# A change to a kernel

A Trainium2 kernel in Tile. Each change is traced through the code before it is run; then its result is given, and at the end why.

## The inputs

From the reference program:

~~~python
D_MODEL = 1024
BATCH = 1
SEQ = 512
DEPTH = 2
GRID_W = 64
CTX_LEN = 256
N_MOD = 6
NORM_EPS = 1e-6
SHORT_CONV = 3
RW_HEADS = 6
RW_HEAD_DIM = 64
RW_WIDTH = RW_HEADS * RW_HEAD_DIM
RW_DECAY_RANK = 64
RW_A_RANK = 64
RW_GATE_RANK = 128
RW_DECAY_SCALE = 0.6065306597
RW_GN_EPS = 64e-5
L2_EPS = 1e-12
MLA_HEADS = 6
MLA_Q_RANK = 256
MLA_KV_RANK = 128
MLA_NOPE_DIM = 64
MLA_ROPE_DIM = 32
MLA_V_DIM = 64
MLA_QK_DIM = MLA_NOPE_DIM + MLA_ROPE_DIM
MLA_WIDTH = MLA_HEADS * MLA_V_DIM
AXIS_ROPE_DIM = MLA_ROPE_DIM // 2
ROPE_THETA = 10000.0
Q_BLOCK = 128
HY_WIDTH = 256
HY_GROUPS = 4
HY_ORDER = 2
HY_POS_BANDS = 16
HY_POS_DIM = 1 + 2 * HY_POS_BANDS
HY_FILTER_HIDDEN = 64
HY_SHORT_DECAY_PCT = 0.3
HY_LONG_DECAY_PCT = 1.5
HY_DECAY_TARGET = 1e-2
PEER_HEADS = 8
PEER_N_KEYS = 128
PEER_N_EXPERTS = PEER_N_KEYS * PEER_N_KEYS
PEER_TOPK = 16
PEER_QUERY_DIM = 256
PEER_HALF = PEER_QUERY_DIM // 2
PEER_CHUNK = 128
MLA_PROJ = MLA_Q_RANK + MLA_KV_RANK + MLA_ROPE_DIM
~~~

The reference program's inputs, by name, type and shape:

~~~text
x: float32 [1, 512, 1024]
c: float32 [1, 1024]
ctx: float32 [1, 256, 1024]
c_ctx: float32 [1024]
mod_w: float32 [2, 1024, 6144]
mod_b: float32 [2, 6144]
mix_norm: float32 [2, 1024]
w_in: float32 [2, 1024, 2592]
w_out: float32 [2, 1024, 1024]
rw_conv: float32 [2, 3, 1408]
rw_decay_up: float32 [2, 2, 64, 384]
rw_decay0: float32 [2, 2, 384]
rw_a_up: float32 [2, 2, 64, 384]
rw_a0: float32 [2, 2, 384]
rw_gate_up: float32 [2, 128, 384]
rw_k_k: float32 [2, 384]
rw_k_a: float32 [2, 384]
rw_r_k: float32 [2, 384]
rw_gn_g: float32 [2, 384]
rw_gn_b: float32 [2, 384]
mla_q_norm: float32 [2, 256]
mla_w_uq: float32 [2, 256, 576]
mla_kv_norm: float32 [2, 128]
mla_w_ukv: float32 [2, 128, 768]
mla_q_gain: float32 [2, 96]
mla_k_gain: float32 [2, 96]
hy_conv: float32 [2, 3, 768]
hy_w1: float32 [2, 33, 64]
hy_b1: float32 [2, 64]
hy_freq1: float32 [2, 64]
hy_w2: float32 [2, 64, 64]
hy_b2: float32 [2, 64]
hy_freq2: float32 [2, 64]
hy_w3: float32 [2, 64, 1024]
hy_b3: float32 [2, 1024]
hy_bias: float32 [2, 2, 256]
ffn_norm: float32 [2, 1024]
peer_wq: float32 [2, 1024, 2048]
peer_keys: float32 [2, 8, 2, 128, 128]
peer_u: float32 [2, 16384, 1024]
peer_v: float32 [2, 16384, 1024]
~~~

## The kernel

This version passes the check below. Parts that the changes do not touch are left out, as marked.

~~~python
import itertools
import math
from contextlib import ExitStack
import numpy as np
import concourse.bass as bass
import concourse.tile as tile
from concourse import mybir
from concourse.masks import make_identity
F32 = mybir.dt.float32
F32R = mybir.dt.float32r
F16 = mybir.dt.float16
I32 = mybir.dt.int32
# ... lines 13 to 19 left out
TC, TL = 256, 512
TT = TC + TL
# ... lines 22 to 58 left out
def rope_consts():
    inv = 10000.0 ** (-np.arange(0, 16, 2, dtype=np.float64) / 16)
    t = np.arange(TL)
# ... lines 62 to 64 left out
    r = np.stack([np.broadcast_to(cs[:, :, None], (TL, 2, 2, 8)), np.stack([-sn, sn], 2)], 1)
# ... lines 66 to 85 left out
def layouts(i):
# ... lines 87 to 89 left out
    o["xT"] = cc(np.concatenate([a["ctx"][0], a["x"][0]], 0).T.reshape(8, 128, TT).transpose(1, 0, 2))
    o["cT"] = cc(np.stack([a["c_ctx"], a["c"][0]], -1).reshape(8, 128, 2).transpose(1, 0, 2))
    o["mod_w"] = a["mod_w"]
    o["mod_b"] = cc(a["mod_b"].reshape(2, 48, 128).transpose(0, 2, 1))
    o["norms"] = cc(np.stack([a["mix_norm"], a["ffn_norm"]], 1).reshape(2, 2, 8, 128).transpose(0, 3, 1, 2))
    w = a["w_in"]
    w = np.concatenate([w[:, :, :1408], w[:, :, 1824:], w[:, :, 1408:1824], np.zeros((2, D, 96), np.float32)], 2)
    o["w_in"] = cc(w.reshape(2, 8, 128, 21, 128).transpose(0, 3, 2, 1, 4))
    o["w_out"] = cc(a["w_out"].reshape(2, 8, 128, 8, 128).transpose(0, 3, 2, 1, 4))
    conv = np.concatenate([a["rw_conv"], a["hy_conv"]], 2)
    o["conv"] = cc(conv.reshape(2, 3, 17, 128).transpose(0, 3, 2, 1))
    o["updn"] = cc(np.concatenate([a["rw_decay_up"], a["rw_a_up"]], 2).transpose(0, 2, 1, 3))
    vec = np.stack([a["rw_decay0"][:, 0], a["rw_decay0"][:, 1], a["rw_a0"][:, 0], a["rw_a0"][:, 1],
                    a["rw_k_k"], a["rw_k_a"], a["rw_r_k"]], 1)
    o["rvec"] = cc(vec.reshape(2, 7, 3, 128).transpose(0, 3, 2, 1))
    o["gate_up"] = a["rw_gate_up"]
    gn = np.stack([a["rw_gn_g"], a["rw_gn_b"]], 1).reshape(2, 2, 3, 2, 64)
    o["gn"] = cc(gn.transpose(0, 3, 2, 1, 4).reshape(2, 2, 384))
    o["mlan"] = cc(np.concatenate([a["mla_q_norm"], a["mla_kv_norm"]], 1).reshape(2, 3, 128).transpose(0, 2, 1))
    o["w_uq"] = cc(a["mla_w_uq"].reshape(2, 2, 128, 576).transpose(0, 2, 1, 3))
    kv = a["mla_w_ukv"].reshape(2, 128, 6, 2, 64).transpose(0, 1, 3, 2, 4)
    o["w_ukv"] = cc(kv.reshape(2, 128, 768))
    o["qkg"] = cc(np.stack([a["mla_q_gain"], a["mla_k_gain"]], 1)[:, :, 64:].reshape(2, 64))
    o["qkc"] = cc(np.stack([a["mla_q_gain"], a["mla_k_gain"]], -1))
    o["hw1"], o["hw2"] = a["hy_w1"], a["hy_w2"]
    o["hvec"] = cc(np.stack([a["hy_b1"], a["hy_freq1"], a["hy_b2"], a["hy_freq2"]], -1))
    w3 = np.concatenate([a["hy_w3"], a["hy_b3"][:, None]], 1).reshape(2, 65, 2, 2, 2, 128)
    o["hw3"] = cc(w3.transpose(0, 4, 1, 3, 2, 5).reshape(2, 2, 65, 512))
    o["hbias"] = cc(a["hy_bias"].reshape(2, 2, 2, 128).transpose(0, 3, 1, 2))
    o["wq"] = cc(a["peer_wq"].reshape(2, 8, 128, 16, 128).transpose(0, 3, 2, 1, 4))
    o["keysT"] = cc(a["peer_keys"].reshape(2, 16, 128, 128).transpose(0, 3, 1, 2))
    for l in range(2):
        o[f"uv{l}"] = np.concatenate([a["peer_u"][l], a["peer_v"][l]], 1)
    o["uT"] = cc(a["peer_u"].reshape(2, 128, 128, 8, 128).transpose(0, 1, 4, 3, 2))
    for n, L in (("l", TL), ("c", TC)):
        o["fwd" + n], o["inv" + n], o["flt" + n], o["alt" + n] = dft_tables(L)
        o["z" + n], o["win" + n] = hyena_consts(L)
    o["rope"] = rope_consts()
    o["masks"] = mask_consts()
    o["iota"] = np.broadcast_to(np.arange(128, dtype=np.float32), (128, 128)).copy()
    return o
ORDER = [9, 3, 0, 6, 10, 4, 1, 7, 5, 2, 8] + list(range(11, 21))
RC1, RL1 = 0.05, 0.8
PB, RL, ML = 0.7, 0.5, 1.0
HL, HL1 = 1.0, 1.0
GP = 0.0
PV = lambda n: False
REST, GC = 45, 2.8
GS = 2.0 ** 14
SK = 44
# ... lines 140 to 146 stand in the diff
    def __getitem__(self, k):
        return self.tiles[k // self.per][:, k % self.per]
    def pair(self, g):
        k = 2 * g
        return self.tiles[k // self.per][:, k % self.per:k % self.per + 2]
class Picks:
    def __init__(self, k, li, tiles, xd, pk):
        self.k, self.nc, self.li, self.tiles, self.xd, self.pk = k, k.nc, li, tiles, xd, pk
        self.n, self.rows, self.used, self.pools, self.last = 128 * len(tiles), [], 0, [], None
        self.ad = k.dram.tile([len(tiles), 128, 1024], F32, name=f"ad{li}")
    def pool(self, pool, bufs):
        self.pools.append([pool, bufs, []])
    def left(self):
        return len(self.rows) < self.n
    def fetch(self, n):
        while len(self.rows) < min(n, self.n):
            pool, bufs, held = min(self.pools, key=lambda p: p[2][-p[1]] if len(p[2]) >= p[1] else -1)
            if len(held) >= bufs:
                self.use(held[-bufs] + 2)
            j, k = divmod(len(self.rows), 128)
            row = pool.tile([128, 2048], F32, name="row")
            self.nc.gpsimd.indirect_dma_start(out=row, out_offset=None, in_=self.k.io[f"uv{self.li}"],
                                              in_offset=bass.IndirectOffsetOnAxis(ap=self.tiles[j][0][:, k:k + 1], axis=0))
            held.append(len(self.rows))
            self.rows.append((row, pool))
    def use(self, n):
        nc = self.nc
        while self.used < min(n, len(self.rows)):
            j, k = divmod(self.used, 128)
            row, pool = self.rows[self.used]
            if k == 0:
                self.x = self.pk.tile([128, 1024], F32, name="xk")
                nc.sync.dma_start(self.x, self.xd[j])
                self.acc = self.pk.tile([128, 1024], F32, name="acc")
            act = pool.tile([128, 1], F32, name="act")
            nc.vector.scalar_tensor_tensor(row[:, 0:1024], row[:, 0:1024], 1.0, self.x, op0=OP.mult, op1=OP.mult, accum_out=act)
            self.used += 1
            self.finish()
            self.last = (j, k, row, act)
            if k == 127:
                self.finish()
                nc.sync.dma_start(self.ad[j], self.acc)
    def flush(self):
        self.use(self.n)
        self.finish()
    def finish(self):
        nc = self.nc
        if self.last:
            j, k, row, act = self.last
            nc.scalar.activation(act, act, AF.Gelu)
            nc.vector.tensor_tensor(act, act, self.tiles[j][1][:, k:k + 1], op=OP.mult)
            if k == 0:
                nc.vector.tensor_scalar(self.acc, row[:, 1024:], act, None, op0=OP.mult)
            else:
                nc.vector.scalar_tensor_tensor(self.acc, row[:, 1024:], act, self.acc, op0=OP.mult, op1=OP.add)
            self.last = None
class K:
    def __init__(self, tc, io, out, dbg=None):
        self.tc, self.nc, self.io, self.out, self.dbg = tc, tc.nc, io, out, dbg or {}
        self.ev = 0
        self.wcut, self.wload, self.wdeep = 8, None, 6
# ... lines 208 to 214 left out
    def pool(self, name, bufs=1, **k):
        return self.tc.tile_pool(name=name, bufs=bufs, **k)
# ... lines 217 to 224 left out
    def ps(self, tag, shape=(512,)):
        return self.psum.tile([128, *shape], F32, name=tag, tag=tag, bufs=1 if tag in ("tr", "hy") else 2)
# ... lines 227 to 239 left out
    def run(self):
        tc, nc, io = self.tc, self.nc, self.io
        with ExitStack() as es:
            P = lambda n, b=1, **k: es.enter_context(self.pool(n, b, **k))
# ... lines 244 to 275 left out
            self.x = [io["xT"][:, :, 0:TC], io["xT"][:, :, TC:TT]]
# ... lines 277 to 280 left out
    def weave(self, *tracks):
        q = [[float(t0), n, g, None] for n, (t0, g) in enumerate(tracks)]
        while q:
            ready = [t for t in q if t[3] is None or t[3]()]
            t = min(ready, key=lambda t: (t[0], t[1]))
            if t[3] is not None:
                t[3] = None
                t[0] = max(t[0], min(x[0] for x in q))
            r = next(t[2], self)
            if r is self:
                q.remove(t)
            elif callable(r):
                t[3] = r
            else:
                t[0] += r or 0.0
    def scaled(self, gen, f):
        for r in gen:
            yield r if callable(r) or r is None else r * f
# ... lines 299 to 319 left out
    def mods(self, li, side, bufs, hb):
        nc, io = self.nc, self.io
        m = self.modc[li] = self.keep.tile([128, 48, 2], F32, name=f"modc{li}")
        sc = self.nrm[li] = self.keep.tile([128, 2, 8, 2], F32, name=f"sc{li}")
        with self.pool("modp", side=side) as mp, self.pool("modw", 4, side=side) as mw:
            b = mp.tile([128, 48], F32, name="b")
            nc.sync.dma_start(b, io["mod_b"][li])
            nr = mp.tile([128, 2, 8], F32, name="nr")
            nc.sync.dma_start(nr, io["norms"][li])
            for g in range(12):
                p = self.ps("ch")
                for k in range(8):
                    w = mw.tile([128, 512], F32, name="w", bufs=bufs)
                    nc.sync.dma_start(w, io["mod_w"][li, 128 * k:128 * k + 128, g * 512:(g + 1) * 512])
                    wh = mw.tile([128, 512], F32R, name="wh", bufs=hb)
                    wl = mw.tile([128, 512], F32R, name="wl", bufs=hb)
                    nc.scalar.activation(wh, w, AF.Copy)
                    (nc.gpsimd if k % 4 == 3 else nc.vector).tensor_tensor(wl, w, wh.bitcast(F32), op=OP.subtract)
                    self.mm(p[0:4], self.sil[:, k], wh, k == 0, False)
                    self.mm(p[0:4], self.sil[:, k], wl, False, k == 7)
                row = mp.tile([4, 512], F32, name="row", bufs=2)
                nc.scalar.activation(row, p[0:4], AF.Copy)
                p = self.ps("ch")
                for k in range(4):
                    self.mm(p[:, 2 * k:2 * k + 2], row[:, k * 128:(k + 1) * 128], self.sel)
                nc.vector.tensor_tensor(m[:, 4 * g:4 * g + 4], p[:, 0:8].rearrange("p (m b) -> p m b", b=2),
                                        b[:, 4 * g:4 * g + 4, None].to_broadcast([128, 4, 2]), op=OP.add)
                if g in (3, 9):
                    f = g // 6
                    q = 8 * (3 * f + 1)
                    nc.vector.scalar_tensor_tensor(sc[:, f], m[:, q:q + 8, :], 1.0,
                                                   nr[:, f, :, None].to_broadcast([128, 8, 2]), op0=OP.add, op1=OP.mult)
                self.mark(("mod", li, g))
                yield 4
# ... lines 354 to 377 left out
    def open_layer(self, li, es, deep):
        nc = self.nc
        P = lambda n, b=1: es.enter_context(self.pool(n, b))
        self.par, lp, zp = P("par"), P("lay"), P("zl")
        self.lp = lp
        if li:
            self.load_par(li)
        self.S = lp.tile([128, 2, 3, 64], F32, name="S")
        nc.vector.memset(self.S, 0.0)
        self.kTc = lp.tile([97, 6, TC], F32, name="kTc")
        nc.gpsimd.memset(self.kTc[96:97], 1.0)
        self.Vc = lp.tile([128, 2, 3, 3, 64], F32, name="Vc")
        nc.gpsimd.memset(self.Vc[:, :, :, 1], 1.0)
        return zp.tile([128, 21, TL], F32, name="zl")
    def open_late(self, li):
        self.late = ExitStack()
        self.pk, self.gp = [self.late.enter_context(self.pool(n, k, side="right")) for n, k in (("pk", 1), ("gat", 4))]
        self.xs = Chunks(*[self.row().rearrange("p (k t) -> p k t", t=TL) for _ in range(2)])
        self.xc = None if li else Chunks(self.row().rearrange("p (k t) -> p k t", t=TC))
    def row(self):
        return self.gp.tile([128, 2048], F32, name="row")
    def open_rwkv(self, es):
        P = lambda n, b=1: es.enter_context(self.pool(n, b))
        z = P("rwz")
        self.nBz, self.Ktz = [z.tile([128, 8, 2, 64], F32, name=n) for n in ("nBz", "Ktz")]
        self.halves = [z.tile([128, 8, 2, 64], F16, name=n) for n in ("Ahz", "Alz", "Xz", "Dz")]
        for t in (self.nBz, self.Ktz, *self.halves):
            self.nc.gpsimd.memset(t, 0.0)
        self.rwd, self.rws = P("rwd"), P("rws", 2)
    def layer0(self):
        with ExitStack() as lay, ExitStack() as es:
            zc_pool = self.pool("zc", side="right")
            zc = zc_pool.__enter__().tile([128, 21, TC], F32, name="zc")
            zl = self.open_layer(0, lay, 1)
            ymc, yml = [[z[:, 11], z[:, 15], z[:, 12]] for z in (zc, zl)]
            mixc, mixl = [[z[:, 0], z[:, 1], z[:, 2], *y, z[:, 13], z[:, 14]] for z, y in ((zc, ymc), (zl, yml))]
            def project():
                yield NL
                yield from self.scaled(self.project_both(0, zc, zl, "left"), PB)
            self.weave((0, self.mods(0, "right", 6, 4)), (0, project()))
            self.open_rwkv(es)
            self.rwk = [es.enter_context(self.pool(n, k)) for n, k in (("rwk", 1), ("rwp", 2))]
            def hyenas():
                yield from self.hyena_filters(0, 0, "right")
                yield from self.hyena(0, 0, zc, "right")
                yield self.after("xc")
                zc_pool.__exit__(None, None, None)
                yield from self.hyena_filters(0, 1, "right")
                yield from self.hyena(0, 1, zl, "right")
            def attention():
                yield from self.mla(0, 0, [zc[:, m] for m in range(17, 21)], ymc, "left")
                yield self.after(("rwkv", 0, 0))
                yield from self.mixed(0, 0, mixc, "left")
                self.mark("xc")
                yield from self.mla(0, 1, [zl[:, m] for m in range(17, 21)], yml, "left")
# ... lines 433 to 442 stand in the diff
        self.dump("xf01", [self.x[1][:, k] for k in range(8)])
    def layer1(self):
        if self.done:
            return
        with ExitStack() as lay, ExitStack() as es:
            zl = self.open_layer(1, lay, 2)
            zkv = self.lp.tile([128, 2, TC], F32, name="zkv")
            yml = [zl[:, 11], zl[:, 15], zl[:, 12]]
            ctx = ExitStack()
            z = {}
            def scan():
                yield self.after("rwc")
                yield from self.scaled(self.rwkv(1, (0, z["c"], False)), RC1)
                ctx.close()
                self.rwk = [es.enter_context(self.pool(n, k)) for n, k in (("rwk", 1), ("rwp", 2))]
                self.mark("rw1")
                yield from self.scaled(self.rwkv(1, (1, zl, True)), RL1)
            def hyenas():
                yield from self.hyena_filters(1, 1, "left")
                self.mark("flt")
                yield self.after("rw1")
                yield from self.hyena(1, 1, zl, "left")
            def attention():
                self.wcut = 4
                yield from self.project(1, 1, [(m, zl[:, m]) for m in ORDER], "right", self.h1)
                self.wcut = 8
                self.mark("pl1")
                yield self.after("xc1", "flt")
                self.open_rwkv(es)
                zc = z["c"] = ctx.enter_context(self.pool("zc")).tile([128, 7, TC], F32, name="zc")
                self.rwk = [ctx.enter_context(self.pool(n, k)) for n, k in (("rwk", 1), ("rwp", 2))]
                self.mark("rwc")
                yield from self.project(1, 0, [(m, zc[:, m - 3] if m < 10 else zkv[:, m - 19]) for m in ORDER if m in (3, 4, 5, 6, 7, 8, 9, 19, 20)], "right")
                yield from self.mla(1, 0, [None, None, zkv[:, 0], zkv[:, 1]], None, "right")
                yield from self.mla(1, 1, [zl[:, m] for m in range(17, 21)], yml, "right")
            self.weave((0, self.context_out()), (0, attention()), (0, scan()), (0, self.scaled(hyenas(), HL1)))
            es.close()
            self.open_late(1)
            self.flat(self.mixed(1, 1, [zl[:, 0], zl[:, 1], zl[:, 2], *yml, zl[:, 13], zl[:, 14]], "left"))
        if self.done:
            return
        self.flat(self.ffn(1))
        self.late.close()
        self.dump("xf11", [self.x[1][:, k] for k in range(8)])
# ... lines 487 to 513 stand in the diff
            nc.vector.tensor_tensor(x[k], x[k], rb[:, :T], op=OP.mult)
    def norm_apply(self, li, f, b, x, T, pool=None):
        nc = self.nc
        if pool:
            hi = pool.tile([128, 8, T], F32R, name=f"hhi{b}")
            lo = pool.tile([128, 8, T], F32R, name=f"hlo{b}")
        for k in range(8):
            h = x[k]
            scale, bias = self.nrm[li][:, f, k, b:b + 1], self.modc[li][:, 24 * f + k, b:b + 1]
            if k % 2:
                nc.vector.tensor_scalar(h, h, scale, bias, op0=OP.mult, op1=OP.add)
            else:
                nc.scalar.activation(h, h, AF.Identity, scale=scale, bias=bias)
            if pool:
                nc.scalar.activation(hi[:, k], h, AF.Copy)
                (nc.vector if k % 2 else nc.gpsimd).tensor_tensor(lo[:, k], h, hi[:, k].bitcast(F32), op=OP.subtract)
        if not pool:
            return None, None, x
        return [hi[:, k] for k in range(8)], [lo[:, k] for k in range(8)], x
    def split(self, w_dram, eng, wts=None):
        wts = wts or self.wts
        wl = wts.tile([128, 8, 128], F32R, name="wl")
        wh = wts.tile([128, 8, 128], F32R, name="wh")
        n = self.wcut
        for k in range(0, 8, n):
            s = slice(k, k + n)
            w = (self.wload or wts).tile([128, n, 128], F32, name="w", bufs=self.wdeep if self.wload else 2)
            self.nc.sync.dma_start(w, w_dram[:, s])
            self.nc.scalar.activation(wh[:, s], w, AF.Copy)
            i = eng.tensor_tensor(wl[:, s], w, wh[:, s].bitcast(F32), op=OP.subtract)
            if eng is not self.nc.vector:
                self.lastp = i.ins
        return wh, wl
    def linear(self, w_dram, h, T, wts=None):
        if h[0] is None:
            p = self.ps("mm")
            w = (wts or self.wts).tile([128, 8, 128], F32, name="wh")
            self.nc.sync.dma_start(w, w_dram)
            for k in range(8):
                self.mm(p[:, :T], w[:, k], h[2][k], k == 0, k == 7)
            return p
        return self.product(self.split(w_dram, self.nc.gpsimd, wts), h, T)
    def product(self, w, h, T):
        p = self.ps("mm")
        (wh, wl), (hi, lo, _) = w, h
        for k in range(8):
            self.mm(p[:, :T], wh[:, k], lo[k][:, :T], k == 0, False)
            self.mm(p[:, :T], wh[:, k], hi[k][:, :T], False, False)
        for k in range(8):
            self.mm(p[:, :T], wl[:, k], hi[k][:, :T], False, k == 7)
# ... lines 564 to 569 left out
    def projected(self, li, b, m, z, p):
        T = TL if b else TC
# ... lines 572 to 578 left out
    def project(self, li, b, tiles, side="right", h=None):
        T = TL if b else TC
        with ExitStack() as es:
            hp = es.enter_context(self.pool("hp", side=side)) if h is None else None
            wts = self.wts = es.enter_context(self.pool("wts", 2, side=side))
            if h is None:
                x = Chunks(hp.tile([128, 8, T], F32, name="h32"))
                self.norm_load(b, x)
                self.norm_stats(x, T)
                h = self.norm_apply(li, 0, b, x, T, hp if b else None)
            for m, z in tiles:
                self.projected(li, b, m, z, self.linear(self.io["w_in"][li, m], h, T, wts))
                yield 6 if b else 3
    def project_both(self, li, zc, zl, side):
        with self.pool("hp", side=side) as hp, self.pool("wts", 2, side=side) as wts:
            self.wts = wts
            xs = [Chunks(z[:, 13:21]) for z in (zc, zl)]
            for b in range(2):
                self.norm_load(b, xs[b])
            yield NS
            for b, T in ((0, TC), (1, TL)):
                self.norm_stats(xs[b], T)
            yield self.after(("mod", 0, 3))
            self.load_par(li)
            h = [self.norm_apply(li, 0, b, xs[b], T, hp) for b, T in ((0, TC), (1, TL))]
            for m in ORDER:
                w = self.split(self.io["w_in"][li, m], self.nc.gpsimd, wts)
                for b, z in ((0, zc), (1, zl)):
                    self.projected(li, b, m, z[:, m], self.product(w, h[b], TL if b else TC))
                yield 7
    def mixed(self, li, b, mix, side):
        if self.done:
            return
        nc = self.nc
        T = TL if b else TC
        self.dump(f"mix{li}{b}", mix)
        with self.pool("op", side=side) as op, self.pool("opx", 1 if b else 3, side=side) as ox, self.pool("wts", 2, side=side) as wts:
            if b:
                self.norm_load(b, self.xs)
                hi = op.tile([128, 8, T], F32R, name="mhi")
                lo = op.tile([128, 8, T], F32R, name="mlo")
                for k in range(8):
                    nc.scalar.activation(hi[:, k], mix[k], AF.Copy)
                    nc.vector.tensor_tensor(lo[:, k], mix[k], hi[:, k].bitcast(F32), op=OP.subtract)
                h = ([hi[:, k] for k in range(8)], [lo[:, k] for k in range(8)], None)
                sums = self.ps("tr")
            else:
                h = (None, None, mix)
            xn = self.dram.tile([128, 8, T], F32, name=f"xm{li}{b}")
            for m in range(8):
                if b:
                    x = self.xs[m]
                else:
                    x = ox.tile([128, T], F32, name="x")
                    nc.sync.dma_start(x, self.x[b][:, m])
                p = self.linear(self.io["w_out"][li, m], h, T, wts)
# ... lines 635 to 641 stand in the diff
                self.norm_scale(sums, self.xs, T)
        self.dump(f"xm{li}{b}", [self.x[b][:, k] for k in range(8)])
    def flip(self, out, src, h):
        if h.start:
            self.mm(out, src, self.eye[h])
        else:
            self.nc.tensor.transpose(out, src, self.ident[h, h])
    def rwkv(self, li, *jobs):
        nc = self.nc
        if self.done:
            return
        H = (slice(0, 64), slice(64, 128))
        wd, ws = self.rwd, self.rws
        wk, wp = self.rwk
        if True:
            W = max(TL if b else TC for b, _, _ in jobs)
            alloc = lambda n, T, **k: wk.tile([128, W], F32, name=n, **k)[:, :T]
            keys, vy, made = {}, {}, {}
            def parts(b, z, full, j):
                T = TL if b else TC
                o = 0 if full else -3
                return T, z[:, 9 + o], z[:, j] if full else None, z[:, 3 + o + j], z[:, 6 + o + j]
            def prep(b, z, full, j, s, ready):
                T, zd, zr, zk, zv = parts(b, z, full, j)
                nseg = T // 256
                if s == 0:
                    if j == 0:
                        yield self.after(*[("z", li, b, m) for m in ((9, 10) if full else (9,))])
                        nc.scalar.activation(zd[0:64], zd[0:64], AF.Tanh)
                        if full:
                            nc.scalar.activation(z[:, 10], z[:, 10], AF.Tanh, scale=0.5)
                            nc.vector.tensor_scalar(z[:, 10], z[:, 10], 0.5, 0.5, op0=OP.mult, op1=OP.add)
                    yield self.after(*[("z", li, b, m) for m in ((j, 3 + j, 6 + j) if full else (3 + j, 6 + j))])
                    keys[b, j] = self.rwkv_keys(j, T, zk, alloc)
                sg2 = (s, nseg - 1 - s)
                tok = [slice(256 * g, 256 * g + 256) for g in sg2]
                def dv(ap):
                    v = ap.rearrange("p (g t) -> p g t", t=256)
                    if nseg == 1:
                        return v[:, 0:1, :].to_broadcast([128, 2, 256])
                    return v if s == 0 else v[:, ::-1]
                made[b, j, s] = yield from self.rwkv_group(j, tok, dv, zd, zr, zk, *keys[b, j], full, wp, wd, ws, H, ready)
            def chain(b, z, full, j, s):
                T, zd, zr, zk, zv = parts(b, z, full, j)
                nseg, nch = T // 256, T // 64
                c3 = lambda ap: ap.rearrange("p (c t) -> p c t", t=64)
                if s == 0:
                    Vt = c3(alloc("Vt", T))
                    self.to_tok(Vt, [zv[:, 64 * c:64 * c + 64] for c in range(nch)])
                    vy[b, j] = Vt, c3(alloc("Y", T)) if full else None
# ... lines 692 to 699 left out
            steps = [(b, z, full, j, s) for b, z, full in jobs for j in range(3) for s in range((TL if b else TC) // 256)]
# ... lines 701 to 731 left out
    def rwkv_keys(self, j, T, zk, alloc):
# ... lines 733 to 743 left out
        rb = alloc("rb", T).rearrange("p (h k) -> p h k", k=64)
        nc.vector.tensor_copy(rb, rn[:, :, None].to_broadcast([128, 2 * nt, 64]))
        p = self.ps("rw")
        for i in range(nt):
            nc.tensor.transpose(p[:, i * 128:(i + 1) * 128],
                                rb[:, 2 * i:2 * i + 2].rearrange("p h k -> p (h k)"), self.ident)
# ... lines 750 to 752 left out
    def rwkv_group(self, j, tok, dv, zd, zr, zk, kk, kka, full, wp, wd, ws, H, ready):
# ... lines 754 to 853 left out
        T = wp.tile([128, 8, 64], F32, name="T", bufs=1)
        nc.vector.tensor_tensor(T, prod((Dz, X1)), XT, op=OP.add)
        Ktok = wp.tile([128, 8, 64], F32, name="Ktok", bufs=1)
        Btok = wp.tile([128, 8, 64], F32, name="Btok", bufs=1)
# ... lines 858 to 915 left out
    def rwkv_read(self, j, T, Y, zr, zk, Vt, sg, dst, alloc):
# ... lines 917 to 926 left out
        sq = alloc("sq", T).rearrange("p (c k) -> p c k", k=64)
        nc.scalar.activation(sq, y, AF.Square)
        vr = self.tiny.tile([128, 8], F32, name="vr")[:, :nch]
        nc.vector.tensor_reduce(vr, sq, axis=AX.X, op=OP.add)
# ... lines 931 to 935 left out
        rkr = alloc("rkr", T, tag="rb")
# ... lines 937 to 943 left out
        nc.vector.tensor_tensor(sq, Vt, bl(bo), op=OP.mult)
        nc.gpsimd.tensor_tensor(y, y, sq, op=OP.add)
        p = self.ps("rw")
        self.mm(p[:, :T], self.gup[:, j * 128:(j + 1) * 128], sg)
        g = alloc("g", T, tag="rb")
# ... lines 949 to 954 left out
    def mla(self, li, b, zq, ym, side):
        tc, nc = self.tc, self.nc
        T = TL if b else TC
# ... lines 958 to 964 left out
        with ExitStack() as es:
            P = lambda n, bb=1, **k: es.enter_context(self.pool(n, bb, **k))
            ap, qp, aw = P("mla", side=side), P("mlaq", side=side), P("mlaw", 3, side=side)
            p = self.ps("tr")
            for n in range(3):
                if n < 2 and not full:
                    continue
                sq = aw.tile([128, T], F32, name="sq", tag="PT")
                nc.scalar.activation(sq, zq[n], AF.Square)
                for i in range(nt):
                    c = 4 * i + (2 if n == 2 else 0)
                    self.mm(p[:, c:c + 2], sq[:, i * 128:(i + 1) * 128], self.ones[:, 0:2], n != 1, n > 0)
# ... lines 977 to 985 left out
            p = self.ps("tr")
# ... lines 987 to 998 left out
            for g3 in range(3):
# ... lines 1000 to 1003 left out
                for g in (1, 0):
# ... lines 1005 to 1031 left out
                    if b:
                        for i in range(nt):
                            xr = x[:, i, :, 64:96]
                            tmp = qp.tile([128, 2, 32], F32, name="rt", bufs=2)
# ... lines 1036 to 1044 left out
                    for h in range(2):
                        p = self.ps("tr")
# ... lines 1047 to 1053 left out
                for h in range(2):
# ... lines 1055 to 1064 left out
                    p = self.ps("tr")
# ... lines 1066 to 1070 left out
                    for n, kt in enumerate(kts):
                        p = self.ps("tr")[:, :T]
                        self.mm(p, kTl[:, h, 128 * kt:128 * kt + 128] if kt < 4 else self.kTc[:, hd, 128 * kt - 512:128 * kt - 384], qT[:, h])
                        PT = aw.tile([128, T], F32, name="PT")
# ... lines 1075 to 1081 left out
                    yield self.after(("hy", li, b, g3 // 2))
# ... lines 1083 to 1095 left out
    def hyena_filters(self, li, b, side):
# ... lines 1097 to 1099 left out
        L = TL if b else TC
# ... lines 1101 to 1104 left out
        with self.pool("hyf", side=side) as wp:
# ... lines 1106 to 1118 left out
            p = self.ps("hy")
# ... lines 1120 to 1122 left out
            p = self.ps("hy")
# ... lines 1124 to 1127 left out
            for m in range(2):
# ... lines 1129 to 1133 left out
                for i in range(nt):
# ... lines 1135 to 1137 left out
                    p = self.ps("hy")
# ... lines 1139 to 1151 left out
                p = self.ps("hy")
# ... lines 1153 to 1157 left out
                for s, src in ((0, hs), (1, hd)):
                    for i in range(hn):
                        st = wp.tile([128, 2, 4, 128], F32, name="st")
                        for e in range(2):
# ... lines 1162 to 1164 left out
                            p = self.ps("hy")
# ... lines 1166 to 1175 left out
                        if s == 0 and i == 0:
                            p = self.ps("hy")
# ... lines 1178 to 1182 left out
    def hyena(self, li, b, z, side):
# ... lines 1184 to 1186 left out
        L = TL if b else TC
# ... lines 1188 to 1191 left out
        with self.pool("hy", side=side) as hp:
# ... lines 1193 to 1198 left out
            for m in range(2):
                u = z[:, 15 + m]
                for o in range(2):
# ... lines 1202 to 1206 left out
                    p = self.ps("hy", (2, hn, 128))
# ... lines 1208 to 1213 left out
                    for i in range(hn):
                        C = hp.tile([128, 2, 4, 128], F32, name="C")
                        nc.sync.dma_start(C, self.coefs[b][m, o, :, :, i].rearrange("p s (a c) -> p s a c", a=4))
                        p = self.ps("hy", (4, 128))
# ... lines 1218 to 1226 left out
                    p = self.ps("hy", (2, 256))
# ... lines 1228 to 1243 left out
                self.mark(("hy", li, b, m))
    def token_major(self, h32, i, dst):
        for g in range(2):
            p = self.ps("tr")
# ... lines 1248 to 1250 left out
    def retrieve(self, li, hs, sv, si, wts):
        nc, io = self.nc, self.io
        with self.pool("topk2", 2) as t2:
            for m in range(16):
                key = t2.tile([128, 128], F32, name="key")
                nc.sync.dma_start(key, io["keysT"][li, :, m])
                w = self.split(io["wq"][li, m], nc.gpsimd, wts)
# ... lines 1258 to 1278 left out
    def candidates(self, sv, si, idx, gate, tk, t2):
# ... lines 1280 to 1305 left out
        for h in (slice(0, 4), slice(4, 8)):
            e = t2.tile([128, 50, 16, 4], I16, name="e", bufs=1)
# ... lines 1308 to 1328 left out
    def ffn_out(self, li, b, i, acc, xn, load, tag):
        nc = self.nc
        s = slice(i * 128, (i + 1) * 128)
        for g in range(2):
            x = load(self.x[b][:, 4 * g:4 * g + 4, s])
            a = acc(g)
# ... lines 1335 to 1341 left out
    def ffn(self, li):
# ... lines 1343 to 1350 left out
        xn = self.out if li == 1 else self.dram.tile([128, 8, TL], F32, name=f"xf{li}1")
        Wd = self.dram.tile([G, 128, 128, 32], F32, name=f"Wd{li}")
        gd = self.dram.tile([SK, 128, ND], F32, name=f"gd{li}")
        with ExitStack() as es:
            P = lambda n, bb=1, e=es: e.enter_context(self.pool(n, bb))
            pk, gp, dp = self.pk, self.gp, P("den", 2)
            self.wts = P("wts", 3 if li else 2)
            if not li:
                self.wcut, self.wload = 4, P("wload")
            fp = P("ffn")
            idx, gate = [[(pk if i in gathered else fp).tile([128, 128], dt, name=f"{n}{i}") for i in range(nt)]
                         for n, dt in (("idx", I32), ("gate", F32))]
            xd = self.dram.tile([len(gathered), 128, 1024], F32, name=f"xd{li}")
            picks = self.picks = Picks(self, li, [(idx[i], gate[i]) for i in gathered], xd, pk)
# ... lines 1365 to 1367 left out
            def score(a):
                w = self.split(io["uT"][li, a], nc.gpsimd)
                p = self.product(w, h, ND)
                g = dp.tile([128, ND], F32, name="g", bufs=4 if li else 3)
# ... lines 1372 to 1378 left out
            with ExitStack() as e1:
# ... lines 1380 to 1382 left out
                with ExitStack() as e2:
                    hs = []
                    hc = None if li else P("hc", e=e2)
                    for b in ((1,) if li else (1, 0)):
                        T = TL if b else TC
                        hb = self.norm_apply(li, 1, b, self.xs if b else self.xc, T, fp if b else hc)
                        if b:
                            h = hb
                        for j, i in enumerate(gathered if b == li else ()):
                            xk = self.row()[:, 0:1024]
                            self.token_major(hb[2], i, xk)
                            nc.sync.dma_start(xd[j], xk)
                        hs.append((hb, T, 2 if b > li else 0))
                    for _ in self.retrieve(li, hs, sv, si, self.wts):
# ... lines 1397 to 1418 left out
            accs = [[self.ps(t) for t in u] for u in (("rw", "rw"), ("ch", "ch"), ("tr", "hy"))]
            if nd == 4:
                acc3 = cp.tile([128, 1024], F32, name="acc3", bufs=1)
            loaded = {}
            def load(n):
                if n in early:
                    loaded[n] = cp.tile([128, ND], F32, name="gl", bufs=3)
# ... lines 1426 to 1428 left out
            def coefs(a, g):
                g3 = g.rearrange("p (g t) -> p g t", t=32)
                nc.vector.tensor_tensor(g3, g3, Wt[a // 4][:, :, a % 4], op=OP.mult)
                ch = cp.tile([128, ND], F32R, name="ch", bufs=2 if li else 4)
                cl = cp.tile([128, ND], F32R, name="cl", bufs=2 if li else 4)
# ... lines 1434 to 1436 left out
            def gates(q):
                Wt[q] = cp.tile([128, G, 4, 32], F32, name="W", bufs=WB[li])
# ... lines 1439 to 1445 left out
            def pair(n, f):
# ... lines 1447 to 1454 left out
                else:
                    t = cp.tile([128, 512], F32, name="t", bufs=1)
# ... lines 1457 to 1481 left out
                        pair(n - 2, i // 2)
                done += 1
                with self.tc.issue_after(self.lastp):
                    picks.fetch(min(base + 3 + (NP - base) * done // total, NP))
                if len(marks) >= UD:
                    with self.tc.issue_after(marks[-1][0]):
                        picks.use(marks[-UD][1])
                marks.append((self.lastc, len(picks.rows)))
            if nd == 4:
                pair(126, 0)
                pair(126, 1)
            picks.fetch(NP)
            picks.flush()
            if GB[li]:
                picks.pools.pop()
            ew.close()
            tail = acc3 if nd == 4 else picks.acc
            halves = {(3, g): tail[:, 512 * g:512 * g + 512] for g in range(2)}
            if li:
                fo = P("fo", 2)
            for i in range(3):
                for g in range(2):
                    t = halves[i, g] = (fo.tile([128, 512], F32, name=f"ao{i}{g}", bufs=1) if li else
                                        (dp if g else cp).tile([128, ND], F32, name="g" if g else "gl", bufs=3))
                    self.evac(t, accs[i][g], 1, 2)
            if li:
                def load(ap):
                    x = self.wts.tile([128, 8, 128], F32, name="w", bufs=2)[:, 0:4]
                    nc.sync.dma_start(x, ap)
                    return x
                for i in range(4):
                    self.ffn_out(li, 1, i, lambda g: halves[i, g], xn, load, "mm")
            else:
                self.h1 = self.latents_out(cp, halves, xn)
        self.wcut, self.wload = 8, None
        self.x[1] = xn
    def latents_out(self, cp, acc, xn):
        nc = self.nc
        tiles = [cp.tile([128, 4, TL], F32, name="W", bufs=WB[0]) for _ in range(2)]
        x = Chunks(*tiles)
        self.norm_load(1, x)
        sums = self.ps("tr")
        for g in range(2):
            for i in range(4):
                s = slice(i * 128, (i + 1) * 128)
                p = self.ps("mm")
                for k in range(4):
                    nc.tensor.transpose(p[:, k * 128:(k + 1) * 128], acc[i, g][:, k * 128:(k + 1) * 128], self.ident)
                for k in range(4 * g, 4 * g + 4):
                    nc.vector.scalar_tensor_tensor(x[k][:, s], p[:, (k % 4) * 128:(k % 4) * 128 + 128], self.modc[0][:, 40 + k, 1:2],
# ... lines 1532 to 1538 stand in the diff
        nc, p = self.nc, self.picks
        xc = self.dram.tile([128, 8, TC], F32, name="xf00")
        fo = self.late.enter_context(self.pool("fo", side="right"))
        for j in range(2):
            yield from self.gather(128 * (1 - j), GC)
            a = p.acc if j else fo.tile([128, 1024], F32, name="a")
            if not j:
                nc.sync.dma_start(a, p.ad[0])
            def load(ap):
                x = fo.tile([128, 4, 128], F32, name="x")
                nc.sync.dma_start(x, ap)
                return x
            self.ffn_out(0, 0, j, lambda g: a[:, 512 * g:512 * g + 512], xc, load, "ch")
            yield 4
        self.x[0] = xc
        yield self.after("pl1")
        self.late.close()
        self.mark("xc1")
    def spread(self, i, idx, gate, Wd, tk, st):
        nc = self.nc
        ai = tk.tile([128, 2, 128], I32, name="ai")
        nc.vector.tensor_scalar(ai[:, 0], idx, 7, None, op0=OP.logical_shift_right)
        nc.vector.tensor_scalar(ai[:, 1], idx, 127, None, op0=OP.bitwise_and)
        af = tk.tile([128, 2, 128], F32, name="af")
        nc.vector.tensor_copy(af, ai)
        p = self.ps("tr", (4, 128))
        for z, src in enumerate((af[:, 0], af[:, 1], gate)):
            nc.tensor.transpose(p[:, z], src, self.ident)
        T = tk.tile([128, 128], F32, name="T")
        nc.scalar.activation(T, p[:, 2], AF.Copy, scale=GS)
        T16 = tk.tile([128, 4, 128], F16, name="T16", bufs=2)
        nc.scalar.activation(T16[:, 0:3], p[:, 0:3], AF.Copy)
        nc.scalar.activation(T16[:, 2], T, AF.Copy)
        nc.vector.tensor_tensor(T16[:, 3], T, T16[:, 2], op=OP.subtract)
        iot = self.iota4[:, None].to_broadcast([128, 2, 128, 4])
        for q in range(4):
            stage = st.tile([128, 128, 32], F32, name="stage")
            for r in range(4):
                t0 = 32 * q + 8 * r
                A, B, H, L = [st.tile([128, 2, 128, 4], F16, name=n, bufs=2) for n in "ABHL"]
                V = lambda z: T16[:, z, t0:t0 + 8].rearrange("p (g t) -> p g t", g=2)[:, :, None].to_broadcast([128, 2, 128, 4])
                nc.vector.tensor_tensor(A, iot, V(0), op=OP.is_equal)
                nc.vector.tensor_tensor(B, iot, V(1), op=OP.is_equal)
                nc.vector.tensor_tensor(H, B, V(2), op=OP.mult)
                nc.vector.tensor_tensor(L, B, V(3), op=OP.mult)
                for g in range(2):
                    p = self.ps("ch", (4, 128))
                    for t in range(4):
                        self.mm(p[:, t], H[:, g, :, t], A[:, g, :, t], True, False)
                        self.mm(p[:, t], L[:, g, :, t], A[:, g, :, t], False, True)
# ... lines 1589 to 1596 left out
def kernel(**inputs):
# ... lines 1598 to 1602 left out
    out = nc.dram_tensor("out_0", (128, 8, TL), F32, kind="ExternalOutput").ap()
# ... lines 1604 to 1607 left out
    return np.ascontiguousarray(y.transpose(2, 1, 0)).reshape(1, TL, D)
PHASES=("norm_stats","norm_apply","ffn_ctx_gather","mixed","hyena_filters","ffn_ctx_gather","ffn_ctx_out","retrieve","ffn_ctx","ffn_ctx_end","ffn_lat","spread","fetch","use","ffn_out","token_major","rwkv_group","rwkv_chain","rwkv_keys","top16","candidates","hyena_half","conv_tile")
~~~

## The check

Each version is built for the chip and then run in the instruction-level simulator with its race detector on. The run must end, and the outputs must be finite and agree with the reference within bounds. A version can fail by a data race, a semaphore race, a deadlock, NaN or inf, wrong values, a read of memory that it has not written, or a refusal by the build. The simulator fills memory that was never written with NaN and refuses most reads of bytes that still belong to an earlier tile. Tile gives a tile its slot at its first write; tiles of one tag take their slots in the order in which the code first writes them, while other ready work may be reordered; a deadlock over slots is found when the kernel is built. The race detector takes semaphore waits and drains, with what follows from them, as order. Queue order serves between TensorE's matmuls and transposes, except in the row-tile case below; on another engine it does not order a compute instruction's write after an earlier compute instruction's read, whatever the distance. It also counts as data races, when nothing orders them, two engines on one PSUM bank and 32-partition quadrant, reads included; two matmuls from different row tiles of one tiling mode into one bank and quadrant; and two Pool instructions in which different Q7 cores both read or both write the same 16 partitions, the cores being counted from each operand's start partition. A wait on an engine's compute instruction covers its earlier compute instructions. Most reads of SBUF or PSUM bytes last written under another tensor's name are refused, padding included.

## Change 1, to the kernel above

~~~diff
--- before.py
+++ after.py
@@ -140,7 +140,7 @@
 WB, GB, UD = (2, 2), (1, 1), 1
 SV = ()
 NL, NS = 12, 0.1
-MB = (6, 2)
+MB, CS = (6, 2), 20
 class Chunks:
     def __init__(self, *tiles):
         self.tiles, self.per = tiles, 8 // len(tiles)
@@ -433,10 +433,11 @@
             self.weave((0, self.scaled(self.rwkv(0, (0, zc, True), (1, zl, True)), RL)), (0, self.scaled(hyenas(), HL)), (0, attention()))
             es.close()
             self.open_late(0)
-            with self.pool("sq", 2) as sq:
+            def stats():
+                yield CS
                 self.norm_load(0, self.xc)
-                self.norm_stats(self.xc, TC, sq, "sq")
-            self.weave((0, self.scaled(self.mixed(0, 1, mixl, "left"), ML)), (0, self.mods(1, "right", *MB)))
+                self.norm_stats(self.xc, TC, lambda k: self.pk.tile([128, 1024], F32, name="sq", tag=("xk", "acc")[k % 2])[:, :TC], "hy")
+            self.weave((0, self.scaled(self.mixed(0, 1, mixl, "left"), ML)), (0, self.mods(1, "right", *MB)), (0, stats()))
         if self.done:
             return
         self.flat(self.ffn(0))
@@ -487,27 +488,26 @@
     def norm_load(self, b, x):
         for g in range(4):
             self.nc.sync.dma_start(x.pair(g), self.x[b][:, 2 * g:2 * g + 2])
-    def norm_square(self, p, x, k, T, pool, tag, **bufs):
-        nc = self.nc
-        sq = pool.tile([128, T], F32, name="sq", tag=tag, **bufs)
+    def norm_square(self, p, x, k, T, sq):
+        nc = self.nc
         if k % 2:
             nc.vector.tensor_tensor(sq, x[k], x[k], op=OP.mult)
         else:
             nc.scalar.activation(sq, x[k], AF.Square)
         for i in range(T // 128):
             self.mm(p[:, 2 * i:2 * i + 2], sq[:, i * 128:(i + 1) * 128], self.ones[:, 0:2], k == 0 and i == 0, k == 7)
-    def norm_stats(self, x, T, pool=None, tag="wh"):
-        p = self.ps("tr")
+    def norm_stats(self, x, T, square=None, tag="tr"):
+        p = self.ps(tag)
         for k in range(8):
-            self.norm_square(p, x, k, T, pool or self.wts, tag)
-        self.norm_scale(p, x, T)
-    def norm_scale(self, p, x, T):
+            self.norm_square(p, x, k, T, square(k) if square else self.wts.tile([128, T], F32, name="sq", tag="wh"))
+        self.norm_scale(p, x, T, tag)
+    def norm_scale(self, p, x, T, tag="tr"):
         nc = self.nc
         nt = T // 128
         v = self.tiny.tile([128, 8], F32, name="v")[:, :nt]
         nc.vector.tensor_scalar(v, p[:, 0:2 * nt].rearrange("p (i z) -> p i z", z=2)[:, :, 0], 1.0 / D, 1e-6, op0=OP.mult, op1=OP.add)
         rs = self.rsqrt(v, [128, nt])
-        rb = self.ps("tr")
+        rb = self.ps(tag)
         for i in range(nt):
             nc.tensor.transpose(rb[:, i * 128:(i + 1) * 128], rs[:, i:i + 1].to_broadcast([128, 128]), self.ident)
         for k in range(8):
@@ -635,7 +635,7 @@
                 nc.vector.scalar_tensor_tensor(x, p[:, :T], self.modc[li][:, 16 + m, b:b + 1], x, op0=OP.mult, op1=OP.add)
                 nc.sync.dma_start(xn[:, m], x)
                 if b:
-                    self.norm_square(sums, self.xs, m, T, ox, "sq")
+                    self.norm_square(sums, self.xs, m, T, ox.tile([128, T], F32, name="sq"))
                 yield 6 if b else 3
             self.x[b] = xn
             if b:
@@ -1532,7 +1532,7 @@
                                                    x[k][:, s], op0=OP.mult, op1=OP.add)
             nc.sync.dma_start(xn[:, 4 * g:4 * g + 4], tiles[g])
             for k in range(4 * g, 4 * g + 4):
-                self.norm_square(sums, x, k, TL, self.wload, "w", bufs=self.wdeep)
+                self.norm_square(sums, x, k, TL, self.wload.tile([128, TL], F32, name="sq", tag="w", bufs=self.wdeep))
         self.norm_scale(sums, x, TL)
         return self.norm_apply(1, 0, 1, x, TL, self.late.enter_context(self.pool("hp", side="right")))
     def context_out(self):
~~~

### Trace

1. The diff, hunk by hunk.
- Constants: `MB` keeps (6, 2), and `CS = 20` is new.
- layer0: the pool "sq" with its two buffers is removed. `stats()` becomes a third woven track. Its squares come from `self.pk` under tags "xk" and "acc", [128,1024] F32 sliced to 256 columns, and its PSUM comes from tag "hy".
- `norm_square`: takes a ready buffer `sq` instead of pool, tag and bufs.
- `norm_stats`: takes a function `square` and a PSUM tag, default "tr", and otherwise allocates from `self.wts` under tag "wh".
- `norm_scale`: takes the PSUM tag for `rb`.
- mixed: `sq` is allocated from `ox` at the call.
- latents_out: `sq` is allocated from `self.wload`, tag "w", bufs `self.wdeep`.

2. Weave mechanics. `stats()` first yields 20, so `t[0]` becomes 20. Its second `next` runs the whole body and returns the sentinel `self`, which leads to `q.remove(t)`. At time 0 the tracks run in order n=0,1,2: mixed to its first yield (6), mods to 4, stats to 20. mixed then goes 6, 12, 18, 24 and mods 4 up to 20, where the tie goes to n=1, giving 24. stats runs next, about halfway through both. It never yields a callable, so no `min` over an empty ready list can arise from it.

3. What do the moved reads need? `norm_load(0, self.xc)` reads `self.x[0]`, which `mixed(0, 0, ...)` set to `xm00` in the previous weave. mixed(0,1) assigns only `self.x[1]`. `self.xc` comes from `open_late(0)`: one row of 2048, viewed as 8 x 256. `pair(g)` with `per` = 8 gives `[:, 2g:2g+2]`, so g=0 to 3 fills chunks 0 to 7. Every byte of xc is written before the squares read it.

4. PSUM. Could stats collide with `sums = self.ps("tr")`, which mixed holds from its start to its final `norm_scale`? "tr" has one buffer, so a request for it from the middle track would precede mixed's later accumulations and could never be served. The new argument "hy" is passed to `self.ps(tag)` in `norm_stats` and on through `self.norm_scale(p, x, T, tag)` to `rb = self.ps(tag)`. Neither request in stats names "tr". mods uses "ch" and mixed's products use "mm". The printed tags are mm, ch and rw at two buffers and tr and hy at one, eight banks. The hyena work ended with the earlier weave.

5. Inside "hy" there is one slot for `p` and then `rb`. The last read of `p` is the `tensor_scalar` into `v`. `rb` is first written by the transpose of `rs`, which is derived from `v`. So `p` can be released before `rb` must be written, and there is no cycle. The release puts TensorE's write after the VectorE read with a semaphore.

6. Accumulation bits in the "hy" bank. T=256 gives i=0,1, columns 0:2 and 2:4. k=0,i=0 has start true; the Trainium skill's PSUM page says that this clears the bits of the whole 2 KiB bank over the quadrants written, here all four. k=0,i=1 has no start, finds clear bits and overwrites. k=1 to 7 accumulate. Interleaved groups of the other tracks lie in other banks, so none clears these bits. `v` reads `p[:, 0:4]`, column z=0 of each pair, all written.

7. The borrowed slots. `lambda k` gives "xk" for k=0,2,4,6 and "acc" for k=1,3,5,7, one buffer each in `pk`. k=0: ScalarE writes columns 0:256 of "xk", and two matmuls read 0:128 and 128:256. k=1: VectorE does the same in "acc". k=2 needs the "xk" slot, free once k=0's matmuls are done; these need only xc, `ones` and the "hy" bank. k=7 is alike. No tile here waits on a later one. Are the unwritten columns 256:1024 read? No slice goes past TC, and Picks later makes its own tiles and fills `x` by DMA over all 1024 and `acc` by the k==0 `tensor_scalar` over all 1024.

8. Does a later holder of "xk" or "acc" come before these in code order? `Picks.use` allocates them only in `self.ffn(0)`, after the weave has ended. The shape is the same [128,1024], so the tags grow by nothing; `pk` lives from `open_late` through that use. The removed pool frees space.

9. First-write order of tag "row": formerly xc, xs0, xs1; now xs0 and xs1 are written in mixed's first trip (`norm_load(1, self.xs)`), and xc afterwards. `gp` has four buffers for three live rows, so none of the three waits. The ffn's `xk` rows start with the fourth slot. The first is released after `nc.sync.dma_start(xd[j], xk)`, so the second can be served from that slot without needing xc's. No circular wait appears.

10. Pool nesting. mods opens "modp" and "modw" on the right above `pk` and `gat`; mixed opens its pools on the left. stats opens none, so its run in the middle disturbs no stack.

11. The other call sites. mixed: `ox.tile([128, T], F32, name="sq")` keeps shape and pool; the earlier code passed tag "sq", and the name gives a tag of its own apart from others in `ox`, one buffer. latents_out: `[128, TL]`, tag "w", bufs 6, as before. `project` and `project_both` call `norm_stats(x, T)` with `self.wts` already set; the conditional calls `self.wts` only when `square` is None. No printed caller still passes the old pool argument.

12. Shared `tiny` tiles: `v` and those of `rsqrt` are used by stats midway and by mixed at its end, each a straight-line run with no yield within. The body of `rsqrt` is left out. Operand legality: `tensor_tensor(x[k], x[k], rb[:, :T])` has one PSUM input, on VectorE; the squares are SBUF to SBUF; no Pool instruction is added.

13. Weighing. No hunk yields a fault. The riskiest new access is the middle track's PSUM use while mixed holds "tr"; it is closed by `rb = self.ps(tag)` with "hy" handed through. Second is the reuse of "xk" and "acc", closed by their next holder coming only in the ffn. The forecast is that the version passes; the residue is in the unseen `rsqrt` and in scheduling around single-buffer tags.

Verdict before the run: it passes the check (chance of passing: 91 in 100).

### Result

The version passed the check.

## Why change 1 passed

A near version deadlocked:

~~~text
DeadlockException: Deadlock detected!
Tile tr_10781 (needed by I-10784, InstMatmult from kernel.py::224) is waiting for a slot of tag 'tr' (without tag= or offset=, a tile's tag is its name) of pool 'psum' (bufs=1); all of that tag's slots are held by tr_10168.
Tile sq_10794 (needed by I-10795, InstTensorTensor from kernel.py::494) is waiting for a slot of tag 'acc' of pool 'pk' (bufs=1); all of that tag's slots are held by sq_10786.
Tile sq_10790 (needed by I-10791, InstActivation from kernel.py::496) is waiting for a slot of tag 'xk' of pool 'pk' (bufs=1); all of that tag's slots are held by sq_10782.
[cut]
~~~

From that version to this one:

~~~diff
--- before.py
+++ after.py
@@ -437,5 +437,5 @@
                 yield CS
                 self.norm_load(0, self.xc)
-                self.norm_stats(self.xc, TC, lambda k: self.pk.tile([128, 1024], F32, name="sq", tag=("xk", "acc")[k % 2])[:, :TC])
+                self.norm_stats(self.xc, TC, lambda k: self.pk.tile([128, 1024], F32, name="sq", tag=("xk", "acc")[k % 2])[:, :TC], "hy")
             self.weave((0, self.scaled(self.mixed(0, 1, mixl, "left"), ML)), (0, self.mods(1, "right", *MB)), (0, stats()))
         if self.done:
@@ -497,10 +497,10 @@
         for i in range(T // 128):
             self.mm(p[:, 2 * i:2 * i + 2], sq[:, i * 128:(i + 1) * 128], self.ones[:, 0:2], k == 0 and i == 0, k == 7)
-    def norm_stats(self, x, T, square=None):
-        p = self.ps("tr")
+    def norm_stats(self, x, T, square=None, tag="tr"):
+        p = self.ps(tag)
         for k in range(8):
             self.norm_square(p, x, k, T, square(k) if square else self.wts.tile([128, T], F32, name="sq", tag="wh"))
-        self.norm_scale(p, x, T)
-    def norm_scale(self, p, x, T):
+        self.norm_scale(p, x, T, tag)
+    def norm_scale(self, p, x, T, tag="tr"):
         nc = self.nc
         nt = T // 128
@@ -508,5 +508,5 @@
         nc.vector.tensor_scalar(v, p[:, 0:2 * nt].rearrange("p (i z) -> p i z", z=2)[:, :, 0], 1.0 / D, 1e-6, op0=OP.mult, op1=OP.add)
         rs = self.rsqrt(v, [128, nt])
-        rb = self.ps("tr")
+        rb = self.ps(tag)
         for i in range(nt):
             nc.tensor.transpose(rb[:, i * 128:(i + 1) * 128], rs[:, i:i + 1].to_broadcast([128, 128]), self.ident)
~~~

The easiest place to break is PSUM. `stats()` runs when `CS = 20` is reached, after four of the eight `mixed` trips, while `sums = self.ps("tr")` is still accumulating. By the code, `ps` gives tags "tr" and "hy" one buffer each.

The call passes "hy", and `self.norm_scale(p, x, T, tag)` carries it to `rb = self.ps(tag)`. No other track in this weave uses "hy", and the stats `p` is last read before its `rb` is written.

The near version asked for "tr" in both places. Its message says tr_10781, needed by a matmul, waits for the slot held by tr_10168, likely `sums`. Without `p`, the matmuls of the first two squares cannot run. So sq_10782 keeps "xk" and sq_10786 keeps "acc", and sq_10790 and sq_10794 wait. The two `pk` waits are likely consequences, since those lines stay in the passing version.

The message is cut before the edge back to `sums`. Likely it is tag "v": tiles of one tag are first written in code order, the stats `v` comes before the `v` that reads `sums`, and the stats `v` needs its own `p`. The rule is the stated slot rule, not a chip fact.

The trace in hindsight. Step 4 decided it, with step 5 for the reuse inside "hy". Step 4's "could never be served" is right in outcome, but later accumulations alone do not close a cycle; the trace never names the edge that keeps `sums` from finishing first, likely the shared tag "v" of step 12.

Step 8 says `Picks.use` allocates "only in `self.ffn(0)`". The printed lines do not support that: `context_out` also runs `self.gather`, whose body is left out. Both come after the weave, so its conclusion stands.

The pass settles for this checker the slot order of "row", the one-buffer "xk" and "acc" reuse, and the unseen `rsqrt` of step 12.

To carry over. When a norm or other helper moves into a woven track, compare every single-buffer PSUM tag it requests, in nested helpers too, with the tiles another track keeps open across its yields.
